# A change to a kernel

A Trainium2 kernel in raw Bass. Each change is traced through the code before it is run; then its result is given, and at the end why.

## The inputs

From the reference program:

~~~python
D_MODEL = 1024
BATCH = 1
SEQ = 512
DEPTH = 2
N_A_LAYERS = DEPTH // 2
N_B_LAYERS = DEPTH - N_A_LAYERS
PLE_DIM = 256
NORM_EPS = 1e-6
DN_HEADS = 8
DN_DK = 128
DN_DV = 128
DN_CONV = 4
DN_CHUNK = 64
DN_QK = DN_HEADS * DN_DK
DN_V = DN_HEADS * DN_DV
DN_IN = 2 * DN_QK + 2 * DN_V + 2 * DN_HEADS
DIL_CONFIGS = ((128, 1), (512, 4), (2048, 16))
N_ATT_GROUPS = len(DIL_CONFIGS)
HEAD_DIM = 128
Q_PER_GROUP = 4
KV_PER_GROUP = 2
Q_REP = Q_PER_GROUP // KV_PER_GROUP
ATT_BLOCK = 128
ALIBI_MAX = 8.0
Q_WIDTH = N_ATT_GROUPS * Q_PER_GROUP * HEAD_DIM
KV_WIDTH = N_ATT_GROUPS * 2 * KV_PER_GROUP * HEAD_DIM
ATT_OUT = Q_PER_GROUP * HEAD_DIM
MOE_GROUPS = 4
MOE_EXPERTS_PER_GROUP = 8
MOE_EXPERTS = MOE_GROUPS * MOE_EXPERTS_PER_GROUP
MOE_TOPK = 2
MOE_HIDDEN = 512
MOE_BLOCK = 128
kernel_name = 'yoco_deltanet_dilated_hmoe'
~~~

The reference program's inputs, by name, type and shape:

~~~text
x: float32 [1, 512, 1024]
p: float32 [2, 1, 512, 256]
a_norm: float32 [1, 1024]
a_w_in: float32 [1, 1024, 4112]
a_conv: float32 [1, 4, 3072]
a_A_log: float32 [1, 8]
a_dt_bias: float32 [1, 8]
a_o_norm: float32 [1, 128]
a_w_out: float32 [1, 1024, 1024]
kv_norm: float32 [1024]
w_kv: float32 [1024, 1536]
k_norm: float32 [3, 128]
b_norm: float32 [1, 1024]
b_w_q: float32 [1, 1024, 1536]
b_q_norm: float32 [1, 3, 128]
b_w_out: float32 [1, 512, 1024]
ffn_norm: float32 [2, 1024]
w_router_group: float32 [2, 1024, 4]
b_router_group: float32 [2, 4]
w_router_expert: float32 [2, 1024, 32]
b_router_expert: float32 [2, 32]
w1: float32 [2, 32, 1024, 512]
w3: float32 [2, 32, 1024, 512]
w2: float32 [2, 32, 512, 1024]
ple_norm: float32 [2, 1024]
w_ple_gate: float32 [2, 1024, 1024]
w_ple_proj: float32 [2, 256, 1024]
~~~

## The kernel

This version passes the check below. Parts that the changes do not touch are left out, as marked.

~~~python
from contextlib import ExitStack
import concourse.bass as bass
from concourse import mybir
import numpy as np
F32 = mybir.dt.float32
BF16 = mybir.dt.bfloat16
F32R = mybir.dt.float32r
I32 = mybir.dt.int32
ACT = mybir.ActivationFunctionType
ALU = mybir.AluOpType
AX = mybir.AxisListType
P = 128
D = 1024
SEQ = 512
NT = SEQ // P
# ... lines 16 to 19 left out
HEADS, DK = 8, 128
# ... lines 21 to 25 left out
EXPERTS = MG * ME
PAIRS = EXPERTS // 2
# ... lines 28 to 33 left out
RING = 6
def wait(eng, sem, value):
    if isinstance(value, int) and value <= 0:
        return
    eng.wait_ge(sem, value)
class Chain:
    def __init__(self, eng, sem, start=0):
        self.eng, self.sem, self.n, self.start = eng, sem, 0, start
# ... lines 42 to 50 left out
class Ring:
    def __init__(self, buf, landed):
        self.buf, self.landed = buf, landed
        self.free, self.takes = [None] * RING, [0] * RING
# ... lines 55 to 58 left out
    def arrived(self, pe, slot, i=0):
        pe.wait_ge(self.landed[slot], (self.takes[slot] + 1 + i) * 16)
    def taken(self, slot, sem, value):
        self.takes[slot] += 1
        self.free[slot] = (sem, value)
    def flat(self, slot, n=4096):
        return self.buf[:, slot, 0:n]
class Net:
    pass
def bcast(ap, axis, n):
    shape = list(ap.shape)
    shape.insert(axis, n)
    return ap.unsqueeze(axis).to_broadcast(shape)
PIECES, SLOTS_IN_RING = 6, 10
QUARTERS = 4
TURN = 5
GATE = 0
LOGITS, ODD = MG + EXPERTS, 64
def piece_slot(q, m):
    return (PIECES * q + m) % SLOTS_IN_RING, (PIECES * q + m) // SLOTS_IN_RING
# ... lines 79 to 81 left out
def slot_memory(k, slot):
    if slot < RING:
        return k.ring[:, slot, :]
    return k.ring2[:, slot - RING, :] if slot < RING + 2 else k.ring3[:, slot - RING - 2, :]
def pieces_in_slot(slot):
    return (PAIRS * PIECES - 1 - slot) // SLOTS_IN_RING + 1
def load_expert_pair(k, layer, pair, load):
    for m, w in enumerate((k.w1, k.w3, k.w2)):
        for half in range(2):
            load(2 * m + half, w[layer, half][bass.ds(pair, 1), :, :].rearrange("q p x -> (q p) x"))
def prefetch_experts(sp, k, layer, slots=range(RING)):
# ... lines 93 to 102 left out
def gate(k, layer, half):
# ... lines 104 to 107 left out
def embedded(k, layer, half):
    memory = (k.early_p, k.late_p)[half]
# ... lines 110 to 127 left out
def norm_scalar_rows(act, k, s, arrived=None, tiles=range(0, NT, 2)):
# ... lines 129 to 146 left out
def norm_vector_rows(dve, k, s, arrived=None, tiles=range(1, NT, 2)):
# ... lines 148 to 207 left out
PAIR = 2
def input_scalar(act, k, g):
# ... lines 210 to 218 left out
    for b in range(1, DC, 2):
        act.wait_ge(g.turned, b + 1)
        for c in chunks_of(b):
            last = act.activation(turned_into(k, b)[:, c % 2, :], turned_in(k, b)[:, c % 2, :], ACT.Copy,
                                  scale=k.g_a[:, c:c + 1])
# ... lines 224 to 246 left out
def turned_into(k, b):
    at = b // NT * PAIR * P
# ... lines 249 to 269 left out
        last = pe.matmul(k.bank[2 + j][part_of(j), :], k.w_ab[:, c, :], k.xnT[:, c, :], start=(c < PARTS),
                         stop=(c >= DC - PARTS), skip_group_check=True)
# ... lines 272 to 277 left out
        last = pe.matmul(k.bank[2][:, t * 2 * HEADS:(t + 1) * 2 * HEADS], k.by_gate[:, t * P:(t + 1) * P], k.folded[:, :],
                         start=True, stop=True)
    last.then_inc(g.ab, 1)
def gates_pool(pool, k, g):
    pool.memset(k.by_gate, 0.0).then_inc(g.cleared, 1)
    pool.wait_ge(g.consts, 32)
    first = k.ident[:, 0:2 * HEADS]
    for j in range(1, PARTS):
# ... lines 286 to 288 left out
        first = k.folded[:, :]
# ... lines 290 to 363 left out
     s.Z, s.Ts, s.kS, s.r, s.u, s.us, s.dS, s.St, s.o, s.osq, s.oss, s.ln_o, s.rn_o, s.og_step, s.og, s.low, s.olow, s.w_late) = (
# ... lines 365 to 393 left out
def delta(k, loads, following):
    g = gate_semaphores(k)
    done, added = k.sem("dn_done"), k.sem("dn_added")
    s = delta_semaphores(k)
    R = k.R
    bank = k.bank
# ... lines 400 to 408 left out
    low, high = slice(0, P // 2), slice(P // 2, P)
    sides = ((slice(0, P), slice(0, P)), (low, high))
    with nc_block(k) as block:
        @block.tensor
        def _(pe):
# ... lines 414 to 558 left out
            first = queries_keys(0)
# ... lines 560 to 590 left out
        def _(dve):
# ... lines 592 to 735 left out
        def _(act):
# ... lines 737 to 777 left out
            def root(h):
                act.wait_ge(s.oss, h + 1)
                act.activation(k.rnorm[:, 2, :], bank[2][:, :], ACT.Ln, bias=k.eps[:, 0:1],
                               scale=1.0 / DK).then_inc(s.ln_o, 1)
# ... lines 782 to 807 left out
        def _(pool):
# ... lines 809 to 815 left out
        def _(sp):
            per = P // BLOCK
            def weights(h, what):
                landed = (s.qk_landed, s.vz_landed)[what]
# ... lines 820 to 832 left out
            def scatter(group):
                sp.wait_ge(s.flipped, group + 1)
                for which, src in ((0, k.Tb), (1, k.Lb)):
                    for r in range(per):
# ... lines 837 to 839 left out
                        at = 64 * group + 16 * r
# ... lines 841 to 888 left out
    (s.proj, s.sq, s.sums, s.ln, s.rn, s.out, s.scaled, s.vproj, s.v, s.xh, s.xh_odd, s.xq, s.low) = (
        k.sem(f"{tag}_{name}") for name in
        ("proj", "sq", "sums", "ln", "rn", "out", "scaled", "vproj", "v", "xh", "xh_odd", "xq", "low"))
# ... lines 892 to 895 left out
     s.added) = (
# ... lines 897 to 909 left out
def root(act, k, s, n, bank):
# ... lines 911 to 915 left out
    act.activation(k.rnorm[:, n % 2, :], k.rnorm[:, n % 2, :], ACT.Exp, scale=-0.5).then_inc(s.rn, 1)
# ... lines 917 to 924 left out
        out, bank, rnorm = in_residues(out), residues(bank[:, :]), residues(rnorm)
    else:
        bank = bank[:, :]
    dve.scalar_tensor_tensor(out, bank, gain, rnorm, ALU.mult, ALU.mult).then_inc(s.out, 1)
class Keys:
# ... lines 930 to 936 left out
    def tensor(self, pe):
        k, s, bank = self.k, self.s, self.k.bank
        def sums(j):
            pe.wait_ge(s.low, j + 1)
# ... lines 941 to 986 left out
    def scalar(self, act):
        k, s, bank = self.k, self.s, self.k.bank
        act.activation(k.xn_last[:, HALF:], k.H[:, AHEAD, HALF:], ACT.Square, accum_out=k.ss[:, 0:1]).then_inc(s.ss, 1)
        act.wait_ge(s.var, 1)
        act.activation(k.std[:, AHEAD:NT], k.var[:, AHEAD:NT], ACT.Sqrt).then_inc(s.std, 1)
        act.wait_ge(s.rstd, 1)
        act.activation(k.xn_last[:, 0:HALF], k.H[:, AHEAD, 0:HALF], ACT.Copy, scale=k.rstd[:, AHEAD:NT]).then_inc(s.xn_odd, 1)
        act.wait_ge(s.turned, 2)
        for c in range(4):
            last = act.activation(k.xnT[:, 4 + c, AHEAD * P:], bank[7][:, c * P:(c + 1) * P], ACT.Copy,
                                  scale=k.g_kv[:, 4 + c:5 + c])
        last.then_inc(s.xnT_odd, 1)
        act.activation(k.xhT[:, 4:8, AHEAD * P:], bank[7][:, :].rearrange("p (c n) -> p c n", c=4),
                       ACT.Copy).then_inc(s.xh_odd, 1)
# ... lines 1001 to 1007 left out
        for c in range(DC):
            act.activation(k.xhT[:, c, :], k.xhT[:, c, :], ACT.Copy, scale=k.g_b[:, c:c + 1]).then_inc(s.xq, 1)
    def vector(self, dve):
        k, s, bank = self.k, self.s, self.k.bank
# ... lines 1012 to 1020 left out
        low = bank[6][:, :].rearrange("p (c n) -> p c n", c=4)
        dve.tensor_tensor(k.xnT[:, 0:4, AHEAD * P:], low, bcast(k.g_kv[:, 0:4], 2, P), ALU.mult).then_inc(s.xnT, 1)
        dve.tensor_copy(k.xhT[:, 0:4, AHEAD * P:], low).then_inc(s.xh, 1)
# ... lines 1024 to 1033 left out
def attention(k, preceding, load_out, following):
    kv, q, s = feature_semaphores(k, "kf"), feature_semaphores(k, "qf"), attend_semaphores(k)
    keys = Keys(k, kv)
    bank, R = k.bank, k.R
# ... lines 1038 to 1054 left out
    with nc_block(k) as block:
        @block.tensor
        def _(pe):
            def sums(n):
                pe.wait_ge(q.low, n + 1)
                wait(pe, q.ln, n)
# ... lines 1061 to 1079 left out
            def output(out, u, chunks, first, last):
                t, n = place(u)
                w = k.w_out_b
                for c in chunks:
                    ins = pe.matmul(out[:, :], k.aoT[:, c, t * P:(t + 1) * P], w[:, c, n * HALF:(n + 1) * HALF],
                                    start=(c == first), stop=(c == last), skip_group_check=True)
                    if c == last:
                        ins.then_inc(s.done, 1)
            def scores(b):
# ... lines 1089 to 1091 left out
                wait(pe, s.biased, 2 * b)
# ... lines 1093 to 1103 left out
            def combine(b):
# ... lines 1105 to 1108 left out
                wait(pe, s.out, b)
# ... lines 1110 to 1122 left out
            for b in range(-2, NB):
# ... lines 1124 to 1130 left out
                if unit >= 0:
# ... lines 1132 to 1137 left out
                    if unit >= 2:
                        pe.wait_ge(s.added, unit - 1)
# ... lines 1140 to 1150 left out
            for u in range(2 * NT):
                if u in (3, 4):
                    pe.wait_ge(s.added, EARLY_UNITS)
# ... lines 1154 to 1160 left out
        def _(dve):
# ... lines 1162 to 1186 left out
            def add(out_bank, u, times):
                t, n = place(u)
                out = k.H[:, t, n * HALF:(n + 1) * HALF]
                dve.wait_ge(s.done, times)
                if EARLY_UNITS < times <= 2 * EARLY_UNITS:
                    dve.wait_ge(s.added, u + 1)
                dve.tensor_tensor(out, out, out_bank[:, :], ALU.add).then_inc(s.added, 1)
# ... lines 1194 to 1199 left out
            for b in range(-2, NB):
                if 0 <= b + 1 < NB:
                    biased(b + 1)
                if b >= 0:
                    dve.wait_ge(s.turned, b + 1)
                    wait(dve, s.O, b)
# ... lines 1206 to 1218 left out
        def _(act):
# ... lines 1220 to 1229 left out
            for b in range(-2, NB):
                if b >= 0:
                    act.wait_ge(s.turned, b + 1)
                    wait(act, s.O, b)
                    act.activation(k.PTa, bank[TURNED][:, :], ACT.Copy).then_inc(s.PTa, 1)
# ... lines 1235 to 1238 left out
                if b >= 0:
                    act.wait_ge(s.O, b + 1)
                    act.activation(k.aoT[:, blocks[b][0], blocks[b][1]::4], bank[OUT][:, 0:P],
                                   ACT.Copy).then_inc(s.out, 1)
# ... lines 1243 to 1248 left out
        def _(pool):
# ... lines 1250 to 1254 left out
        def _(sp):
# ... lines 1256 to 1259 left out
def route_semaphores(k, layer):
    s = norm_semaphores(k, f"rt{layer}")
    (s.stored, s.tokens, s.logits, s.gdiff, s.gexp, s.ediff, s.eexp, s.chosen, s.ranks, s.most, s.steps, s.places,
     s.parts, s.extra, s.sums, s.cleared, s.both, s.even, s.odd, s.blank, s.p, s.product, s.kept) = (
        k.sem(f"rt{layer}_{name}") for name in
# ... lines 1265 to 1269 left out
        last = pe.matmul(out[:, :], memory.inputs[:, c, t * P:(t + 1) * P], memory.weights[:, c, :],
                         start=(c == 0), stop=(c == 1))
# ... lines 1272 to 1279 left out
def keep_half(act, k, s, tiles):
    for t in tiles:
        act.wait_ge(s.product, NT if t >= 2 else t + 1)
        act.activation(k.product[:, t, :], k.bank[product_bank(t)][:, :], ACT.Copy).then_inc(s.kept, 1)
EARLY_SECOND = 2
# ... lines 1285 to 1291 left out
def keep_second(act, k, s):
    act.wait_ge(s.parts, 1)
    for t in range(EARLY_SECOND):
        act.wait_ge(s.product, NT + t + 1)
        act.activation(k.y[:, t * HALF:(t + 1) * HALF], k.bank[early_bank(t)][:, :], ACT.Copy).then_inc(s.kept, 1)
# ... lines 1297 to 1300 left out
        last = pe.matmul(k.bank[c % 2][c % 2 * ODD:c % 2 * ODD + LOGITS, :], k.w_router[:, layer, c, :], k.xnT[:, c, :],
                         start=(c < 2), stop=(c >= DC - 2), skip_group_check=True)
# ... lines 1303 to 1318 left out
        last = pe.matmul(out, k.ones_b, k.M[:, u, :], start=(u == 0), stop=(u == NT - 1))
    last.then_inc(s.ranks, 1)
def route_scalar(act, k, s, layer):
# ... lines 1322 to 1329 left out
    for t in range(1, NT, 2):
        act.activation(k.xn[:, t, :], k.H[:, t, :], ACT.Copy, scale=k.rstd[:, t:t + 1]).then_inc(s.xn_odd, 1)
    act.wait_ge(s.sums, 1)
    act.wait_ge(s.cleared, 1)
    act.activation(k.by_expert[0:LOGITS, :], k.bank[0][0:LOGITS, :], ACT.Copy).then_inc(s.even, 1)
# ... lines 1335 to 1341 left out
def route_vector(dve, k, s, layer):
# ... lines 1343 to 1359 left out
    dve.tensor_copy(k.aux[:, :, :, 0:2], bcast(places, 2, PAIRS)).then_inc(s.places, 1)
# ... lines 1361 to 1367 left out
    dve.tensor_tensor(k.gd[:, :, :], gl, bcast(k.gm[:, :], 2, MG), ALU.subtract).then_inc(s.gdiff, 1)
# ... lines 1369 to 1386 left out
    dve.tensor_tensor(k.ed[:, :], k.m2[:, :], k.m1[:, :], ALU.subtract).then_inc(s.ediff, 1)
# ... lines 1388 to 1398 left out
def weigh_tokens(dve, k, s):
# ... lines 1400 to 1414 left out
    dve.tensor_tensor(parts[:, :, :, :, 2], weights, parts[:, :, :, :, 1], ALU.subtract).then_inc(s.parts, 1)
def count_passes(dve, k, s, layer):
# ... lines 1417 to 1421 left out
    dve.tensor_scalar(k.extra[:, layer:layer + 1], k.most_i[:, :], SLOTS.bit_length() - 1,
                      None, ALU.logical_shift_right).then_inc(s.extra, 1)
# ... lines 1424 to 1428 left out
def expert_semaphores(k, tag):
    s = Net()
    (s.slots, s.shift, s.ids, s.weighed, s.held, s.index, s.weight, s.weight_now, s.xg, s.xturned, s.xT, s.half0, s.half2,
     s.half4, s.h1, s.h3, s.silu, s.hidden, s.hidden_turned, s.hT, s.yps, s.high, s.low, s.Sb,
     s.spread, s.added, s.fetching, s.quarter, s.refilled) = (
         k.sem(f"{tag}_{name}") for name in
         ("slots", "shift", "ids", "weighed", "held", "index", "weight", "weight_now", "xg", "xturned", "xT", "half0", "half2",
          "half4", "h1", "h3", "silu", "hidden", "hidden_turned", "hT", "yps", "high", "low", "Sb",
          "spread", "added", "fetching", "quarter", "refilled"))
    s.last_landed = [k.sem(f"{tag}_last_landed{n}") for n in range(QUARTERS - 1)]
    return s
def build_slots(dve, k, s, pair, i, alone=False):
    if not alone:
        wait(dve, s.ids, i)
        wait(dve, s.weighed, i)
        wait(dve, s.shift, i)
# ... lines 1445 to 1449 left out
    dve.tensor_scalar(ranks, ranks, float(SLOTS), None, ALU.subtract).then_inc(s.shift, 1)
def identify_tokens(pe, k, s, pair, i, alone=False, bank=4):
    pe.wait_ge(s.slots, i + 1)
    if not alone and bank == 4:
        wait(pe, s.xT, 2 * i)
    for t in range(NT):
        last = pe.matmul(k.bank[bank][:, 0:2], k.slot1h[:, t, :],
                         k.aux[:, t, bass.ds(pair, 1), 0:2].rearrange("p q s -> p (q s)"),
                         start=(t == 0), stop=(t == NT - 1))
# ... lines 1459 to 1461 left out
        last = pe.matmul(k.bank[5][:, 0:6], k.slot1h[:, t, :],
                         k.aux[:, t, bass.ds(pair, 1), 2:8].rearrange("p q s -> p (q s)"),
                         start=(t == 0), stop=(t == NT - 1))
    last.then_inc(s.weighed, 1)
def place_slots(dve, k, s, pair, i, alone=False, bank=4):
# ... lines 1467 to 1470 left out
    if not alone:
        wait(dve, s.xg, 16 * i)
# ... lines 1473 to 1477 left out
        last = dve.tensor_reduce(k.slot_weight[half, bass.ds(pair, 1)], k.bank[5][half, 3 * e:3 * e + 3], AX.X, ALU.add)
    last.then_inc(s.weight, 1)
def fetch_rows(pool, k, s, layer, i, alone=False):
    pool.wait_ge(s.index, i + 1)
    if not alone:
        wait(pool, s.xturned, 2 * i)
    pool.sem_inc(s.fetching, 1)
    pool.indirect_dma_start(
        out=k.xg[:, :], out_offset=None, in_=k.rows[layer][:, :],
        in_offset=bass.IndirectOffsetOnAxis(ap=k.index[:, 0:1], axis=0),
        bounds_check=SEQ - 1, oob_is_err=False).then_inc(s.xg, 16)
# ... lines 1489 to 1495 left out
        last = pe.transpose(k.bank[4 + half][:, c * P:(c + 1) * P], k.xg[:, 4 * half + c::DC], k.ident)
# ... lines 1497 to 1503 left out
def hidden(dve, k, s, i):
    dve.wait_ge(s.silu, i + 1)
    dve.wait_ge(s.h3, i + 1)
    dve.tensor_tensor(k.h[:, :], k.h[:, :], k.bank[1][:, :], ALU.mult).then_inc(s.hidden, 1)
def parts_of(k, n):
    return [part[:, n * HALF:(n + 1) * HALF] for part in (k.high, k.low)]
def mark_tokens(dve, k, s, pair, i, alone=False):
    if not alone:
        wait(dve, s.high, 2 * i)
        wait(dve, s.spread, 8 * i)
    dve.wait_ge(s.weight, i + 1)
# ... lines 1515 to 1522 stand in the diff
                                 ALU.subtract).then_inc(s.low, 1)
def add_results(dve, k, s, i, js):
    for j in js:
        n, t = j // NT, j % NT
        dve.wait_ge(s.spread, 8 * i + j + 1)
        out = k.H[:, t, n * HALF:(n + 1) * HALF]
        dve.tensor_tensor(out, out, k.bank[6 + j % 2][:, :], ALU.add).then_inc(s.added, 1)
# ... lines 1530 to 1549 stand in the diff
def spread(pe, k, s, i, js, alone=False):
    for j in js:
        n, t = j // NT, j % NT
        if j == js[0]:
            pe.wait_ge(s.Sb, i + 1)
            pe.wait_ge(s.low, 2 * i + n + 1)
        if not alone or j >= 2:
            wait(pe, s.added, 8 * i + j - 1)
        for m, part in enumerate(parts_of(k, n)):
            last = pe.matmul(k.bank[6 + j % 2][:, :], k.Sb[:, t * P:(t + 1) * P], part, start=(m == 0), stop=(m == 1))
        last.then_inc(s.spread, 1)
def expert_up(pe, k, m, half, memory, out, done, arrived, each=None):
    if arrived:
        arrived(2 * m + half)
    w = memory(2 * m + half).rearrange("p (c e n) -> p c e n", e=2, c=DC // 2)
    for c in range(DC // 2):
        at = half * DC // 2 + c
        for e in range(2):
            last = pe.matmul(out[e * SLOTS:(e + 1) * SLOTS, :], k.xT[:, at, e * SLOTS:(e + 1) * SLOTS], w[:, c, e, :],
                             start=(at == 0), stop=(at == DC - 1))
        if each and c < DC // 2 - 1:
            last.then_inc(each, 1)
    last.then_inc(done, 1)
def expert_turn(pe, k, s, i):
    pe.wait_ge(s.hidden, i + 1)
    for c in range(FC):
        last = pe.transpose(k.bank[0][:, c * P:(c + 1) * P], k.h[:, c::FC], k.ident)
    last.then_inc(s.hidden_turned, 1)
def expert_down(pe, k, s, i, memory, arrived, alone=False):
    pe.wait_ge(s.hT, i + 1)
    if not alone:
        wait(pe, s.low, 2 * i)
    for c in range(FC):
        slot = 4 + c // 2
        if arrived and c % 2 == 0:
            arrived(slot)
        for n in range(2):
            last = down_product(pe, k, memory(slot), c, n)
            if c == FC - 1:
                last.then_inc(s.yps, 1)
        if c == 1:
            last.then_inc(s.half4, 1)
def down_product(pe, k, piece, c, n):
    w = quarter(piece, c % 2 * 2 + n).rearrange("p (e n) -> p e n", e=2)
    for e in range(2):
        last = pe.matmul(k.bank[2 + n][e * SLOTS:(e + 1) * SLOTS, :], k.hT[:, c, e * SLOTS:(e + 1) * SLOTS], w[:, e, :],
# ... lines 1596 to 1630 stand in the diff
SECOND_IDS = 7
def experts_tensor(pe, k, s, r, layer):
    R = k.R
    landed = landed_counts(k, layer)
    def pair(j, q, first=False, second=False, last=False):
        i = TURN * j + q
        memory = lambda m: slot_memory(k, piece_slot(q, m)[0])
        def arrived(m):
            if second and m == 4:
                pe.wait_ge(s.refilled, 16 * (QUARTERS - 1))
            slot, time = piece_slot(q, m)
            sem, base = landed[slot]
            pe.wait_ge(sem, j * (16 * TURN * PIECES // SLOTS_IN_RING) + (base + 16 * (time + 1)))
        if not (last or first):
# ... lines 1645 to 1647 left out
        expert_up(pe, k, 0, 0, memory, k.bank[0], s.half0, arrived, s.quarter if first else None)
        pe.wait_ge(s.xT, 2 * i + 2)
        if first:
            identify_weights(pe, k, s, i + 1, i + 1)
        expert_up(pe, k, 0, 1, memory, k.bank[0], s.h1, arrived)
        if first:
            pe.wait_ge(r.extra, 1)
            pe.wait_ge(r.kept, NT + EARLY_SECOND)
        else:
            spread(pe, k, s, i - 1, (0, 1))
        expert_up(pe, k, 1, 0, memory, k.bank[1], s.half2, arrived)
        if not first:
            spread(pe, k, s, i - 1, (2, 3))
        expert_up(pe, k, 1, 1, memory, k.bank[1], s.h3, arrived)
        if not first:
            spread(pe, k, s, i - 1, (4, 5))
        if not last:
            turn_rows(pe, k, s, i + 1, 0)
        expert_turn(pe, k, s, i)
        if not first:
# ... lines 1668 to 1674 stand in the diff
    early_second(pe, k, r)
    pe.wait_ge(r.parts, 1)
    identify_weights(pe, k, s, 0, 0)
    turn_rows(pe, k, s, 0, 0)
    turn_rows(pe, k, s, 0, 1)
    pe.wait_ge(r.kept, 3)
    identify_tokens(pe, k, s, 1, 1, bank=SECOND_IDS)
    turns = PAIRS // TURN
    for q in range(TURN):
        pair(0, q, first=(q == 0), second=(q == 1))
    with pe.Fori(1, turns) as j:
# ... lines 1686 to 1694 stand in the diff
            place_slots(dve, k, s, i + 1, i + 1)
        if not last:
            weigh_slots(dve, k, s, i + 1, i + 1)
        if not first:
            add_results(dve, k, s, i - 1, range(4))
        hidden(dve, k, s, i)
        if not first:
            add_results(dve, k, s, i - 1, (4, 5))
        if not last:
            evacuate_rows(dve, k, s, layer, i + 1, 0)
        if not first:
            add_results(dve, k, s, i - 1, (6, 7))
        mark_tokens(dve, k, s, i, i)
        if not last:
            evacuate_rows(dve, k, s, layer, i + 1, 1)
        if not (last or second_last):
# ... lines 1711 to 1721 stand in the diff
    weigh_tokens(dve, k, r)
    weigh_slots(dve, k, s, 0, 0)
    build_slots(dve, k, s, 1, 1)
    evacuate_rows(dve, k, s, layer, 0, 0)
    evacuate_rows(dve, k, s, layer, 0, 1)
    place_slots(dve, k, s, 1, 1, bank=SECOND_IDS)
    dve.wait_ge(r.tokens, 16)
    pair(0, first=True)
    with dve.Fori(1, PAIRS - 2) as i:
        pair(i)
# ... lines 1732 to 1740 stand in the diff
    fetch_rows(pool, k, s, layer, 0)
    with pool.Fori(1, PAIRS) as i:
        fetch_rows(pool, k, s, layer, i)
def ended(s, n):
    i, m = n // PIECES, n % PIECES
    return s.frees[m], (i + 1) * (2 if m == PIECES - 1 else 1)
def experts_loads(sp, k, s, r, layer):
    landed = [sem for sem, _ in landed_counts(k, layer)]
    def refill_first(m, src):
        if m == 4:
            slot = piece_slot(1, m)[0]
            for n in range(QUARTERS):
                if n < QUARTERS - 1:
                    sp.wait_ge(s.quarter, n + 1)
                else:
                    sp.wait_ge(*ended(s, 0))
                sp.dma_start(quarter(slot_memory(k, slot), n), quarter(src, n)).then_inc(
                    s.refilled if n < QUARTERS - 1 else landed[slot], 16)
    def load_last(m, src):
        if m == PIECES - 1:
            slot = piece_slot(0, m)[0]
            sem, count = ended(s, PAIRS * PIECES - 1 - SLOTS_IN_RING)
            sp.wait_ge(sem, count)
            for at, (c, n) in enumerate(LAST_ORDER):
                which = c % 2 * 2 + n
                sp.dma_start(quarter(slot_memory(k, slot), which), quarter(src, which)).then_inc(
                    s.last_landed[at] if at < QUARTERS - 1 else landed[slot], 16)
    def load_of(j, q, pieces=range(PIECES)):
        def load(m, src):
            if m not in pieces:
                return
            slot = piece_slot(q, m)[0]
            n = PIECES * q + m
            if j is not None and n >= SLOTS_IN_RING:
                sem, count = ended(s, n - SLOTS_IN_RING)
                sp.wait_ge(sem, j * (TURN * (2 if sem is s.yps else 1)) + count)
            elif j is not None:
                sem, count = ended(s, TURN * PIECES + n - SLOTS_IN_RING)
                sp.wait_ge(sem, (j - 1) * (TURN * (2 if sem is s.yps else 1)) + count)
            elif n >= SLOTS_IN_RING:
                sp.wait_ge(*ended(s, n - SLOTS_IN_RING))
            sp.dma_start(slot_memory(k, slot), src).then_inc(landed[slot], 16)
# ... lines 1783 to 1785 left out
    load_expert_pair(k, layer, 1, load_of(None, 1, (1,)))
    sp.wait_ge(r.logits, 1)
    sp.wait_ge(s.xg, 16)
    load_expert_pair(k, layer, 1, load_of(None, 1, (0,)))
    load_expert_pair(k, layer, 1, refill_first)
    load_expert_pair(k, layer, 1, load_of(None, 1, (5,)))
    for q in range(2, TURN):
        load_expert_pair(k, layer, q, load_of(None, q))
    with sp.Fori(1, PAIRS // TURN) as j:
        for q in range(TURN):
            load_expert_pair(k, layer, TURN * j + q, load_of(j, q))
# ... lines 1797 to 1806 stand in the diff
        if first:
# ... lines 1808 to 1852 stand in the diff
        from_p(pe, k, k.late_p, k.bank[4 + t], t)
AHEAD = NT - 1
def rows_ahead(k, t):
    return (k.xg[:, :], k.xT[:, :, :].rearrange("p c n -> p (c n)"), k.y[:, :])[t]
def turn_ahead(pe, k, a, chunks):
# ... lines 1858 to 1866 left out
def ahead_scalar(act, k, s, a, j):
    t = j // 2
    if j % 2 and t < AHEAD:
        if t == AHEAD - 1:
            load_sqrt_table(act, k)
        act.wait_ge(s.sum, j + 1)
        act.activation(rows_ahead(k, t), k.H[:, t, :], ACT.Square, accum_out=k.ss[:, t:t + 1]).then_inc(a.ss, 1)
        if t == AHEAD - 1:
            act.wait_ge(a.var, 1)
            act.activation(k.std[:, 0:AHEAD], k.var[:, 0:AHEAD], ACT.Sqrt).then_inc(a.std, 1)
            act.wait_ge(a.rstd, 1)
            act.activation(rows_ahead(k, 1), k.H[:, 1, :], ACT.Copy, scale=k.rstd[:, 1:2]).then_inc(a.xn_odd, 1)
            act.activation(k.scrap[:, :], k.eps, ACT.Sigmoid)
    if j == 2 * AHEAD:
        act.wait_ge(s.sum, j + 1)
        act.activation(k.product[:, 0, :], k.H[:, AHEAD, 0:HALF], ACT.Square, accum_out=k.ss[:, AHEAD:NT]).then_inc(a.ss, 1)
        for c in range(1, DC, 2):
            act.wait_ge(a.turned, c + 1)
            act.activation(k.xhT[:, c, 0:AHEAD * P], k.bank[2 + c % 4][:, 0:AHEAD * P], ACT.Copy).then_inc(a.xnT_odd, 1)
            act.wait_ge(a.xnT_odd, c // 2 + 1)
            act.activation(k.xnT[:, c, 0:AHEAD * P], k.xhT[:, c, 0:AHEAD * P], ACT.Copy, scale=k.g_kv[:, c:c + 1])
def ahead_vector(dve, k, s, a, j):
# ... lines 1889 to 1896 left out
    if j == 2 * AHEAD:
        for c in range(0, DC, 2):
            dve.wait_ge(a.turned, c + 1)
            dve.tensor_copy(k.xhT[:, c, 0:AHEAD * P], k.bank[2 + c % 4][:, 0:AHEAD * P]).then_inc(a.xnT, 1)
            dve.wait_ge(a.xnT, c // 2 + 1)
# ... lines 1902 to 1908 stand in the diff
        if j == 0:
            pe.wait_ge(s.gates, 16)
            norm_chunk(pe, s, DC - 4)
        elif j == 1:
            R.arrived(pe, GATE)
        else:
            pe.wait_ge(s.prod, j - 1)
        w = (k.ring3[:, 0, :], R.flat(GATE))[n].rearrange("p (c n) -> p c n", c=DC)
# ... lines 1917 to 1923 left out
        last.then_inc(s.gate, 1)
        if a and j == 2 * AHEAD:
            turn_ahead(pe, k, a, range(DC // 2))
    R.taken(GATE, s.gate, 2 * NT)
def embed_scalar(act, k, s, a, layer):
# ... lines 1929 to 1931 left out
    for j in range(2 * NT):
        act.wait_ge(s.gate, j + 1)
        if j >= 2:
            act.wait_ge(s.sum, j - 1)
        act.activation(k.sg[:, j % 2, :], k.bank[j % 2][:, :], ACT.Sigmoid,
                       scale=k.rstd[:, j // 2:j // 2 + 1]).then_inc(s.sig, 1)
# ... lines 1938 to 1941 left out
def embed_vector(dve, k, s, r, a, layer):
    for c in range(0, DC, 2):
        raw_chunk_vector(dve, k, s, c, k.g_ple[:, layer, :], 4)
    dve.wait_ge(r.kept, NT + EARLY_SECOND)
    for j in range(2 * NT):
        t, n = j // 2, j % 2
        dve.wait_ge(s.sig, j + 1)
        early = k.y[:, t * HALF:(t + 1) * HALF] if t < EARLY_SECOND else None
        product = k.product[:, t, :] if n == 0 else k.bank[4 + t][:, :] if early is None else early
        dve.tensor_tensor(k.sg[:, j % 2, :], k.sg[:, j % 2, :], product, ALU.mult).then_inc(s.prod, 1)
        dve.wait_ge(s.prod, j + 1)
        out = k.H[:, t, n * HALF:(n + 1) * HALF]
        dve.tensor_tensor(out, out, k.sg[:, j % 2, :], ALU.add).then_inc(s.sum, 1)
        if a:
            ahead_vector(dve, k, s, a, j)
def feed_forward(k, layer, following):
# ... lines 1958 to 1991 stand in the diff
            inverse_deviation(dve, k, e)
            embed_vector(dve, k, e, r, a, layer)
        @block.scalar
# ... lines 1995 to 2002 stand in the diff
                squares_scalar(act, k, e, t)
            deviation(act, k, e)
            embed_scalar(act, k, e, a, layer)
        @block.gpsimd
# ... lines 2007 to 2013 stand in the diff
                sp.dma_start(slot_memory(k, slot), src).then_inc(m.landed, 16)
            for dst, src in embedded(k, layer, 0):
                sp.dma_start(dst, src).then_inc(r.p, 16)
            sp.dma_start(k.early_second_p.weights, w_proj_half(k, layer, 1)).then_inc(r.p, 16)
            experts_loads(sp, k, s, r, layer)
            sp.wait_ge(*ended(s, PAIRS * PIECES - 7))
            for dst, src in embedded(k, layer, 1):
                sp.dma_start(dst, src).then_inc(e.p, 16)
            sp.wait_ge(*ended(s, PAIRS * PIECES - 8))
# ... lines 2023 to 2029 stand in the diff
                following(sp)
            else:
                for t in range(NT):
                    sp.wait_ge(e.sum, 2 * (t + 1))
                    sp.dma_start(k.out_t[:, t, :], k.H[:, t, :]).then_inc(k.s_out, 16)
# ... lines 2035 to 2045 left out
CONSTS = (("ident", P), ("ones", P), ("iota", SLOTS), ("first", EXPERTS), ("eps", 1), ("place", 2 * NT))
TRIANGLES = (("before", P), ("upto", P))
def host_constants():
    i = np.arange(P)
    t = {
        "ident": np.eye(P),
        "ones": np.ones((P, P)),
        "before": (i[:, None] < i[None, :]),
# ... lines 2054 to 2068 left out
def build(nc, t, out):
    with ExitStack() as ctx:
# ... lines 2071 to 2073 left out
        def sb(name, shape, dt=F32):
# ... lines 2075 to 2078 left out
        def sem(name):
            k.sems.append(nc.alloc_semaphore(name=name))
            return k.sems[-1]
        k.sem = sem
        k.bank = [ctx.enter_context(nc.psum_tensor(f"bank{i}", [P, HALF], F32)) for i in range(8)]
# ... lines 2084 to 2101 left out
        k.ident, k.ones, k.iota, k.first, k.eps, k.place = (
            k.consts[:, int(end) - n:int(end)] for (_, n), end in zip(CONSTS, ends))
# ... lines 2104 to 2118 left out
        k.extra = sb("extra", [P, 2], I32)
        k.s_out = k.sem("stored")
        k.R = Ring(k.ring, [k.sem(f"landed{i}") for i in range(RING)])
        k.landed_more = [k.sem(f"landed_more{i}") for i in range(SLOTS_IN_RING - RING)]
# ... lines 2123 to 2229 left out
        def load_first_query(sp):
            sp.dma_start(*group(t["b_w_q"][0], 0, 0)).then_inc(k.R.landed[0], 16)
        for layer in range(2):
# ... lines 2233 to 2252 left out
                k.weight_now = sb("weight_now", [P, 1])
# ... lines 2254 to 2259 left out
                k.Sb = sb("Sb", [P, SEQ], F32R)
                with phase():
                    early_weights = sb("early_weights", [P, 2, HALF])
                k.high, k.low = (sb(name, [P, D], F32R) for name in ("high", "low"))
# ... lines 2264 to 2339 left out
~~~

## The check

Each version is built for the chip and then run in the instruction-level simulator with its race detector on. The run must end, and the outputs must be finite and agree with the reference within bounds. A version can fail by a data race, a semaphore race, a deadlock, NaN or inf, wrong values, a read of memory that it has not written, or a refusal by the build. The simulator fills memory that was never written with NaN and refuses most reads of bytes that still belong to an earlier tile. The race detector takes semaphore waits and drains, with what follows from them, as order. Queue order serves between TensorE's matmuls and transposes, except in the row-tile case below; on another engine it does not order a compute instruction's write after an earlier compute instruction's read, whatever the distance. It also counts as data races, when nothing orders them, two engines on one PSUM bank and 32-partition quadrant, reads included; two matmuls from different row tiles of one tiling mode into one bank and quadrant; and two Pool instructions in which different Q7 cores both read or both write the same 16 partitions, the cores being counted from each operand's start partition. A wait on an engine's compute instruction covers its earlier compute instructions. Most reads of SBUF or PSUM bytes last written under another tensor's name are refused, padding included.

## Change 1, to the kernel above

~~~diff
--- before.py
+++ after.py
@@ -1515,8 +1515,8 @@
     dve.tensor_scalar(k.weight_now[:, :], k.slot_weight[:, bass.ds(pair, 1)], 1.0, None,
                       ALU.mult).then_inc(s.weight_now, 1)
     dve.tensor_scalar(k.Sb[:, :], k.token[:, :], k.held[:, bass.ds(pair, 1)], None, ALU.is_equal).then_inc(s.Sb, 1)
-def split_results(dve, k, s, i, ns=range(2)):
-    for n in ns:
+def split_results(dve, k, s, i):
+    for n in range(2):
         high, low = parts_of(k, n)
         dve.wait_ge(s.high, 2 * i + n + 1)
         dve.scalar_tensor_tensor(low, k.bank[2 + n][:, :], k.weight_now[:, 0:1], high, ALU.mult,
@@ -1530,20 +1530,24 @@
 def last_bank(j):
     return (0, 1, 2, 5, 3, 0, 1, 2)[j]
 LAST_BEFORE = {5: 1, 6: 2, 7: 3}
-def add_last(dve, k, s, i, js):
+def split_last(dve, k, last, n):
+    high, low = parts_of(k, n)
+    dve.wait_ge(last.high, n + 1)
+    dve.scalar_tensor_tensor(low, k.bank[2 + n][:, :], k.weight_now[:, 0:1], high, ALU.mult, ALU.subtract).then_inc(last.low, 1)
+def add_last(dve, k, s, js):
     for j in js:
         n, t = j // NT, j % NT
-        dve.wait_ge(s.spread, 8 * i + j + 1)
+        dve.wait_ge(s.spread, j + 1)
         out = k.H[:, t, n * HALF:(n + 1) * HALF]
         dve.tensor_tensor(out, out, k.bank[last_bank(j)][:, :], ALU.add).then_inc(s.added, 1)
-def spread_last(pe, k, s, i):
-    pe.wait_ge(s.Sb, i + 1)
+def spread_last(pe, k, s, marked):
+    pe.wait_ge(*marked)
     for j in range(2 * NT):
         n, t = j // NT, j % NT
         if t == 0:
-            pe.wait_ge(s.low, 2 * i + n + 1)
+            pe.wait_ge(s.low, n + 1)
         if j in LAST_BEFORE:
-            pe.wait_ge(s.added, 8 * i + LAST_BEFORE[j])
+            pe.wait_ge(s.added, LAST_BEFORE[j])
         for q, part in enumerate(parts_of(k, n)):
             last = pe.matmul(k.bank[last_bank(j)][:, :], k.Sb[:, t * P:(t + 1) * P], part, start=(q == 0), stop=(q == 1))
         last.then_inc(s.spread, 1)
@@ -1596,35 +1600,58 @@
                          start=(c == 0), stop=(c == FC - 1), skip_group_check=True)
     return last
 LAST_ORDER = ((2, 0), (3, 0), (2, 1), (3, 1))
-def expert_down_last(pe, k, s, i, memory, arrived):
-    pe.wait_ge(s.hT, i + 1)
-    wait(pe, s.low, 2 * i)
+def last_pieces_arrived(pe, k, s, layer):
+    landed = landed_counts(k, layer)
+    for m in (4, 5):
+        slot, time = piece_slot(0, m)
+        sem, base = landed[slot]
+        pe.wait_ge(sem, PAIRS // TURN * (16 * TURN * PIECES // SLOTS_IN_RING) + base + 16 * (time + 1))
+        for at in range(QUARTERS - 1):
+            if m == 5:
+                pe.wait_ge(s.last_landed[at], 16)
+def expert_down_last(pe, k, s, last_s, layer):
+    landed = landed_counts(k, layer)
+    def arrived(m):
+        slot, time = piece_slot(0, m)
+        sem, base = landed[slot]
+        pe.wait_ge(sem, PAIRS // TURN * (16 * TURN * PIECES // SLOTS_IN_RING) + base + 16 * (time + 1))
+    pe.wait_ge(s.hT, PAIRS)
+    pe.wait_ge(s.low, 2 * (PAIRS - 1))
     arrived(4)
     for c in range(2):
         for n in range(2):
-            last = down_product(pe, k, memory(4), c, n)
-    last.then_inc(s.half4, 1)
+            last = down_product(pe, k, slot_memory(k, 4), c, n)
+    last.then_inc(last_s.half4, 1)
     for at, (c, n) in enumerate(LAST_ORDER):
         if at < QUARTERS - 1:
             pe.wait_ge(s.last_landed[at], 16)
         else:
             arrived(5)
-        last = down_product(pe, k, memory(5), c, n)
+        last = down_product(pe, k, slot_memory(k, 5), c, n)
         if c == FC - 1:
-            last.then_inc(s.yps, 1)
-def expert_scalar(act, k, s, i, alone=False):
-    before = (lambda sem, value: None) if alone else (lambda sem, value: wait(act, sem, value))
+            last.then_inc(last_s.yps, 1)
+def activate_hidden(act, k, s, i, alone=False):
     act.wait_ge(s.h1, i + 1)
-    before(s.hidden_turned, i)
+    if not alone:
+        wait(act, s.hidden_turned, i)
     act.activation(k.h[:, :], k.bank[0][:, :], ACT.Silu).then_inc(s.silu, 1)
     act.wait_ge(s.hidden_turned, i + 1)
     act.activation(k.hT[:, :, :], k.bank[0][:, :].rearrange("p (c n) -> p c n", c=FC), ACT.Copy).then_inc(s.hT, 1)
+def scale_results(act, k, s, i, alone=False):
     act.wait_ge(s.weight_now, i + 1)
-    before(s.low, 2 * i)
-    before(s.spread, 8 * i)
+    if not alone:
+        wait(act, s.low, 2 * i)
+        wait(act, s.spread, 8 * i)
     for n in range(2):
         act.wait_ge(s.yps, 2 * i + n + 1)
         act.activation(parts_of(k, n)[0], k.bank[2 + n][:, :], ACT.Copy, scale=k.weight_now[:, 0:1]).then_inc(s.high, 1)
+def scale_last(act, k, s, last):
+    act.wait_ge(s.weight_now, PAIRS)
+    act.wait_ge(s.low, 2 * (PAIRS - 1))
+    act.wait_ge(s.spread, 8 * (PAIRS - 1))
+    for n in range(2):
+        act.wait_ge(last.yps, n + 1)
+        act.activation(parts_of(k, n)[0], k.bank[2 + n][:, :], ACT.Copy, scale=k.weight_now[:, 0:1]).then_inc(last.high, 1)
 def landed_counts(k, layer):
     return [(k.R.landed[slot], 16 * k.R.takes[slot]) for slot in range(RING)] + [
         (k.landed_more[n], layer * 16 * pieces_in_slot(RING + n)) for n in range(SLOTS_IN_RING - RING)]
@@ -1668,7 +1695,8 @@
             spread(pe, k, s, i - 1, (6, 7))
         if not last:
             turn_rows(pe, k, s, i + 1, 1)
-        (expert_down_last if last else expert_down)(pe, k, s, i, memory, arrived)
+        if not last:
+            expert_down(pe, k, s, i, memory, arrived)
     pe.wait_ge(r.places, 1)
     identify_tokens(pe, k, s, 0, 0)
     first_half(pe, k, r, (3,))
@@ -1686,9 +1714,6 @@
         for q in range(TURN):
             pair(j, q)
     pair(turns, 0, last=True)
-    for slot in range(RING):
-        R.takes[slot] += pieces_in_slot(slot)
-        R.free[slot] = ended(s, SLOTS_IN_RING * (pieces_in_slot(slot) - 1) + slot)
 def experts_vector(dve, k, s, r, layer):
     def pair(i, first=False, second_last=False, last=False):
         if not (first or last):
@@ -1711,11 +1736,6 @@
             build_slots(dve, k, s, i + 2, i + 2)
         if not last:
             split_results(dve, k, s, i)
-            return
-        split_results(dve, k, s, i, (0,))
-        add_last(dve, k, s, i, (0,))
-        split_results(dve, k, s, i, (1,))
-        add_last(dve, k, s, i, range(1, 2 * NT))
     build_slots(dve, k, s, 0, 0)
     place_slots(dve, k, s, 0, 0)
     count_passes(dve, k, r, layer)
@@ -1732,9 +1752,12 @@
     pair(PAIRS - 2, second_last=True)
     pair(PAIRS - 1, last=True)
 def experts_scalar(act, k, s):
-    expert_scalar(act, k, s, 0)
-    with act.Fori(1, PAIRS) as i:
-        expert_scalar(act, k, s, i)
+    activate_hidden(act, k, s, 0)
+    scale_results(act, k, s, 0)
+    with act.Fori(1, PAIRS - 1) as i:
+        activate_hidden(act, k, s, i)
+        scale_results(act, k, s, i)
+    activate_hidden(act, k, s, PAIRS - 1)
 def experts_fetch(pool, k, s, r, layer):
     pool.wait_ge(r.stored, 16 * NT)
     pool.wait_ge(r.blank, 1)
@@ -1797,10 +1820,15 @@
     load_expert_pair(k, layer, PAIRS - 1, load_of(PAIRS // TURN, 0, range(PIECES - 1)))
     load_expert_pair(k, layer, PAIRS - 1, load_last)
 def more_semaphores(k, layer):
-    s = expert_semaphores(k, f"my{layer}")
+    s = Net()
     s.landed, s.done, s.reloaded = (k.sem(f"my{layer}_{name}") for name in ("landed", "done", "reloaded"))
     return s
-def more_experts(eng, k, s, r, layer, body, first=None, then=None):
+def last_semaphores(k, layer):
+    s = Net()
+    s.half4, s.yps, s.high, s.low, s.spread, s.added = (
+        k.sem(f"ml{layer}_{name}") for name in ("half4", "yps", "high", "low", "spread", "added"))
+    return s
+def more_experts(eng, k, m, r, layer, body, first=None, then=None):
     eng.wait_ge(r.extra, 1)
     extra = eng.value_load(k.extra[0:1, layer:layer + 1], min_val=0, max_val=SEQ // SLOTS - 1)
     with eng.If(extra > 0):
@@ -1808,45 +1836,50 @@
             first()
         with eng.Fori(0, extra) as p:
             with eng.Fori(0, PAIRS) as pair:
-                i = p * PAIRS + pair
-                eng.wait_ge(s.done, i + 1)
-                body(i, pair)
+                n = p * PAIRS + pair
+                eng.wait_ge(m.done, n + 1)
+                body(n, PAIRS + n, pair)
+        eng.wait_ge(m.done, extra * PAIRS + 1)
         if then:
-            eng.wait_ge(s.done, extra * PAIRS + 1)
             then()
-def more_tensor(pe, k, s, i, pair):
+def more_tensor(pe, k, s, m, n, i, pair):
+    memory = lambda piece: slot_memory(k, piece)
+    expert_down(pe, k, s, i - 1, memory, None, alone=True)
+    spread(pe, k, s, i - 1, range(NT), alone=True)
+    spread(pe, k, s, i - 1, range(NT, 2 * NT), alone=True)
     identify_tokens(pe, k, s, pair, i, alone=True)
     identify_weights(pe, k, s, pair, i)
     turn_rows(pe, k, s, i, 0)
     turn_rows(pe, k, s, i, 1)
-    pe.wait_ge(s.landed, (i + 1) * (16 * RING))
+    pe.wait_ge(m.landed, (n + 1) * (16 * RING))
     pe.wait_ge(s.xT, 2 * i + 2)
-    memory = lambda m: slot_memory(k, m)
     expert_up(pe, k, 0, 0, memory, k.bank[0], s.half0, None)
     expert_up(pe, k, 0, 1, memory, k.bank[0], s.h1, None)
     expert_up(pe, k, 1, 0, memory, k.bank[1], s.half2, None)
     expert_up(pe, k, 1, 1, memory, k.bank[1], s.h3, None)
     expert_turn(pe, k, s, i)
-    expert_down(pe, k, s, i, memory, None, alone=True)
-    spread(pe, k, s, i, range(NT), alone=True)
-    spread(pe, k, s, i, range(NT, 2 * NT), alone=True)
-def more_vector(dve, k, s, layer, i, pair):
+def more_vector(dve, k, s, m, layer, i, pair):
+    split_results(dve, k, s, i - 1)
+    add_results(dve, k, s, i - 1, range(2 * NT))
+    dve.wait_ge(s.shift, i)
     build_slots(dve, k, s, pair, i, alone=True)
     place_slots(dve, k, s, pair, i, alone=True)
     weigh_slots(dve, k, s, pair, i)
     evacuate_rows(dve, k, s, layer, i, 0)
     evacuate_rows(dve, k, s, layer, i, 1)
+    hidden(dve, k, s, i)
     mark_tokens(dve, k, s, pair, i, alone=True)
-    hidden(dve, k, s, i)
-    split_results(dve, k, s, i)
-    add_results(dve, k, s, i, range(2 * NT))
     dve.wait_ge(s.shift, i + 1)
-    dve.wait_ge(s.added, 8 * i + 8)
-    dve.sem_inc(s.done, 1)
+    dve.wait_ge(s.Sb, i + 1)
+    dve.wait_ge(s.hT, i + 1)
+    dve.sem_inc(m.done, 1)
+def more_scalar(act, k, s, i):
+    scale_results(act, k, s, i - 1, alone=True)
+    activate_hidden(act, k, s, i, alone=True)
 def embed_semaphores(k, layer):
     s = norm_semaphores(k, f"pe{layer}")
-    (s.gate, s.sig, s.prod, s.sum, s.p, s.gates, s.settled) = (
-        k.sem(f"pe{layer}_{name}") for name in ("gate", "sig", "prod", "sum", "p", "gates", "settled"))
+    (s.gate, s.sig, s.prod, s.sum, s.p, s.gates) = (
+        k.sem(f"pe{layer}_{name}") for name in ("gate", "sig", "prod", "sum", "p", "gates"))
     return s
 def second_half(pe, k, tiles):
     for t in tiles:
@@ -1902,7 +1935,6 @@
             dve.tensor_scalar(k.xnT[:, c, 0:AHEAD * P], k.xhT[:, c, 0:AHEAD * P], k.g_kv[:, c:c + 1], None, ALU.mult)
 def embed_tensor(pe, k, s, a):
     R = k.R
-    pe.wait_ge(s.settled, 1)
     turn_residual(pe, k, s, 4)
     for j in range(2 * NT):
         t, n = j // 2, j % 2
@@ -1958,34 +1990,45 @@
     r = route_semaphores(k, layer)
     s = expert_semaphores(k, f"mx{layer}")
     m = more_semaphores(k, layer)
+    last = last_semaphores(k, layer)
+    R = k.R
     e = embed_semaphores(k, layer)
     a = norm_semaphores(k, "ahead") if layer == 0 else None
     s.frees = (s.half0, s.h1, s.half2, s.h3, s.half4, s.yps)
-    settled = [(s.added, 8 * (PAIRS - 1) + NT + t + 1) for t in range(NT)]
+    settled = [(last.added, NT + t + 1) for t in range(NT)]
     by_scalar, by_vector = (0, 1, 2), (3,)
     with nc_block(k) as block:
         @block.tensor
         def _(pe):
             route_tensor(pe, k, r, layer)
             experts_tensor(pe, k, s, r, layer)
-            s.gate_landed = (k.R.landed[GATE], (k.R.takes[GATE] + 1) * 16)
+            s.gate_landed = (R.landed[GATE], (R.takes[GATE] + pieces_in_slot(GATE) + 1) * 16)
+            more_experts(pe, k, m, r, layer, lambda n, i, pair: more_tensor(pe, k, s, m, n, i, pair),
+                         first=lambda: last_pieces_arrived(pe, k, s, layer), then=lambda: pe.wait_ge(m.reloaded, 16))
+            expert_down_last(pe, k, s, last, layer)
+            for slot in range(RING):
+                R.takes[slot] += pieces_in_slot(slot)
+                R.free[slot] = ended(s, SLOTS_IN_RING * (pieces_in_slot(slot) - 1) + slot)
+            R.free[4], R.free[5] = (last.half4, 1), (last.yps, 2)
             pe.wait_ge(s.added, 8 * (PAIRS - 1))
-            spread_last(pe, k, s, PAIRS - 1)
+            spread_last(pe, k, last, (s.Sb, PAIRS))
             pe.wait_ge(e.p, 16 * 2)
             second_half(pe, k, range(EARLY_SECOND, NT))
-            def again():
-                pe.wait_ge(m.reloaded, 16)
-                second_half(pe, k, range(EARLY_SECOND, NT))
-            more_experts(pe, k, m, r, layer, lambda i, pair: more_tensor(pe, k, m, i, pair), then=again)
+            pe.wait_ge(last.added, 2 * NT)
             embed_tensor(pe, k, e, a)
         @block.vector
         def _(dve):
             route_vector(dve, k, r, layer)
             experts_vector(dve, k, s, r, layer)
-            dve.wait_ge(s.added, 8 * PAIRS)
-            dve.sem_inc(m.done, 1)
-            more_experts(dve, k, m, r, layer, lambda i, pair: more_vector(dve, k, m, layer, i, pair))
-            dve.sem_inc(e.settled, 1)
+            def ready():
+                dve.wait_ge(s.Sb, PAIRS)
+                dve.wait_ge(s.hT, PAIRS)
+                dve.sem_inc(m.done, 1)
+            more_experts(dve, k, m, r, layer, lambda n, i, pair: more_vector(dve, k, s, m, layer, i, pair), first=ready)
+            split_last(dve, k, last, 0)
+            add_last(dve, k, last, (0,))
+            split_last(dve, k, last, 1)
+            add_last(dve, k, last, range(1, 2 * NT))
             for t in by_vector:
                 squares_vector(dve, k, e, t)
             variance(dve, k, e, len(by_scalar), len(by_vector))
@@ -1995,8 +2038,8 @@
         def _(act):
             route_scalar(act, k, r, layer)
             experts_scalar(act, k, s)
-            more_experts(act, k, m, r, layer, lambda i, pair: expert_scalar(act, k, m, i, alone=True),
-                         then=lambda: act.activation(k.h[:, 0:1], k.eps, ACT.Sqrt))
+            more_experts(act, k, m, r, layer, lambda n, i, pair: more_scalar(act, k, s, i))
+            scale_last(act, k, s, last)
             load_sqrt_table(act, k)
             for t in by_scalar:
                 act.wait_ge(*settled[t])
@@ -2007,7 +2050,7 @@
         def _(pool):
             route_pool(pool, k, r)
             experts_fetch(pool, k, s, r, layer)
-            more_experts(pool, k, m, r, layer, lambda i, pair: fetch_rows(pool, k, m, layer, i, alone=True))
+            more_experts(pool, k, m, r, layer, lambda n, i, pair: fetch_rows(pool, k, s, layer, i, alone=True))
         @block.sync
         def _(sp):
             def more(slot, src):
@@ -2023,7 +2066,10 @@
             sp.dma_start(*gate(k, layer, 0)).then_inc(e.gates, 16)
             sp.wait_ge(*ended(s, (PAIRS - 1) * PIECES + GATE))
             sp.dma_start(*gate(k, layer, 1)).then_inc(k.R.landed[GATE], 16)
-            more_experts(sp, k, m, r, layer, lambda i, pair: load_expert_pair(k, layer, pair, more),
+            def load_more(n, i, pair):
+                sp.wait_ge(s.yps, 2 * i)
+                load_expert_pair(k, layer, pair, more)
+            more_experts(sp, k, m, r, layer, load_more,
                          first=lambda: sp.wait_ge(*s.gate_landed),
                          then=lambda: sp.dma_start(*gate(k, layer, 1)).then_inc(m.reloaded, 16))
             if following:
~~~

### Trace

1. Hunks in order.
 - `split_results` loses `ns`.
 - `split_last`, `add_last` and `spread_last` move to a `last` semaphore net and count from 0. Banks 2, 3 and `last_bank` are unchanged.
 - `last_pieces_arrived` is new. `expert_down_last` loses its `memory`/`arrived` arguments. `expert_scalar` becomes `activate_hidden` and `scale_results`, and `scale_last` is new.
 - `pair(last)` on PE drops the down product. The `R.takes`/`R.free` update moves to `feed_forward`.
 - The DVE last pair stops after `mark_tokens`. The ACT loop ends at PAIRS-2 plus one `activate_hidden`.
 - `more_experts` keeps counting on `s` with i = PAIRS + n. Its body does down, spread and add of i-1, then up of i. All engines wait for `m.done` at `extra * PAIRS + 1`.
 - `e.settled` is removed, and `pe.wait_ge(last.added, 2 * NT)` is added.
 - On DVE, `dve.wait_ge(s.added, 8 * PAIRS)`, the unconditional `m.done` increment and the `e.settled` increment go. `ready`, `split_last` and `add_last` come in.
 - SP gains `load_more` with `sp.wait_ge(s.yps, 2 * i)`.

2. Does the last pair find its weights? PAIRS = 16 and TURN = 5, so the last pair is (j=3, q=0). Pieces 4 and 5 lie in slots 4 and 5. `arrived(4)` asks 3·48 + base + 16 = base + 160, and slot 4 holds (95-4)//10+1 = 10 pieces, which is 160. For slot 5, one quarter lands on `landed[5]` and three on `last_landed`; all four are waited on. `R.takes` is still unbumped when `landed_counts` is read, so the base is right.

3. Is the gate count still right? `s.gate_landed` is now takes + 10 + 1, taken before the bump. Formerly it was (takes+10)+1. The two are equal.

4. Does SP wait on an increment that moved? `ended` at 96-7 = 89 is i=14, m=5: `s.yps` 30, still given by pair 14. At 88 it is `half4` 15. At 85 it is `h1` 15. At 90 it is `half0` 16, from the last pair's first up product. `R.free[4]` and `R.free[5]` are replaced by `last.half4` 1 and `last.yps` 2, each incremented once or twice in `expert_down_last`. No wait is left starving.

5. Banks 2 and 3 with extra = 0. `expert_down_last` waits `s.low` 30, so pair 14's splits have read them. `scale_last` waits `weight_now` 16, `s.low` 30 and `s.spread` 120, then `last.yps` 1 and 2. `split_last` waits `last.high` n+1. PE's `spread_last` waits `s.Sb` 16 and `last.low` n+1, and `s.added` 120 stands in front of it.
 Bank 0 (j=0) was read by ACT's hT copy, covered by `s.hT` 16. Bank 1 was read by `hidden`, covered by `s.hidden`. Bank 2 (j=2) comes after `last.low` 1. Bank 5 was read by the DVE evacuation and weighing, all before `s.Sb` 16. Bank 3 (j=4) comes after `last.low` 2. Reuses at j=5, 6 and 7 wait `last.added` 1, 2 and 3. These are in order.

6. `add_last` reads and writes H, which pair 14's adds wrote on the same engine. Its order comes from `dve.wait_ge(s.spread, j + 1)`, where PE waited `s.added` 120 before spreading. So that read-after-write on VectorE passes through a semaphore.

7. Extra passes, n=0, i=16. `ready` waits `s.Sb` 16 and `s.hT` 16, which also cover pair 14's adds and splits as earlier DVE instructions. `expert_down(15, alone)` may then write banks 2 and 3, and the spread may write banks 6 and 7.
 `mark_tokens` rewrites `weight_now` and `Sb`. The split's reads of `weight_now` are covered because the adds wait `s.spread`, whose PE matmuls waited `s.low`. SP overwrites slots 0-5 after `s.yps` 32. At n=1, `m.done` 2 follows `s.Sb` 17 and `s.hT` 17, repeating the same cover. At the end, `m.done` = extra·16 + 1 matches the final wait. Helper lines left out (`identify_weights`, `turn_rows`, `weigh_slots`) are not judged.

8. What went with the removed waits? On PE, `e.settled` is replaced by `last.added` 8 before `embed_tensor`, which is equal in force. On ACT, `settled[t]` = (`last.added`, 5+t) stands before each square, for t = 0, 1, 2.
 On DVE, the removed `dve.wait_ge(s.added, 8 * PAIRS)` had stood between the last adds and `for t in by_vector: squares_vector(dve, k, e, t)`, with `by_vector` = (3,).

9. Is that DVE order restored? The new tail is `add_last(dve, k, last, range(1, 2 * NT))`. Its j=7 gives n=1, t=3: it writes `k.H[:, 3, 512:1024]` and increments `last.added` to 8. The next DVE line with extra = 0 or above is `squares_vector(dve, k, e, 3)`, which is given tile 3 of H.
 Between them the printed code has no wait on `last.added`. The last DVE wait is `dve.wait_ge(s.spread, 8)` before the j=7 add, and it cannot cover that add. For j=3 (the first half of tile 3) PE's `LAST_BEFORE` waits reach only `last.added` 3, meaning adds j=0..2, so that write is uncovered too.

10. Could queue order serve? The Trainium skill's VectorE page states that the DRAIN between operations does not make a same-engine read-after-write safe, and that a following op can read a tile's tail stale without a semaphore. The check grants queue order to TensorE only. The surrounding code agrees: `dve.wait_ge(s.prod, j + 1)` stands between a DVE write of `k.sg` and its DVE read.

11. Could `squares_vector` wait inside? Its body is left out. It receives only `k`, `e` and `t`, not `last`. ACT's squares, the other early source on `e`, follow `last.added` 7 at most, not 8. The caller-side wait on the ACT twin suggests the helper does not wait for its rows.

12. Ranking. The unordered read of `k.H[:, 3, :]` by the DVE square, straight after the DVE adds that write it, lies on every schedule and does not depend on `extra`. Nothing else found comes earlier. The forecast is a data race on SBUF tile 3 of H, with some doubt left by the unseen helper body.

Verdict before the run: it fails with a data race (chance of passing: 20 in 100).

### Result

The version failed with a data race.

~~~text
RaceCondition: Single-core race (core 0)
READ(H_2) without proper synchronization with prior op WRITE(H_2) which is DVE instruction #766, but this READ is only synchronized with DVE instructions through #765.
Prior Instruction I-5630 : DVE TensorTensor wait:S[ml0_spread]>=4 out=[dt.float32@H_2_set+3072:[[4096, 128], [1, 512]]] in=[dt.float32@H_2_set+3072:[[4096, 128], [1, 512]], dt.float32@bank5_set:[[512, 128], [1, 512]]] op=AluOpType.add  update:S[ml0_added]++1
Current Instruction I-5639 : DVE TENSOR_TENSOR_REDUCE out=[dt.float32@ring2_3_set+7168:[[8192, 128], [1, 1024]], dt.float32@ss_16_set+3:[[4, 128], [1, 1]]] in=[dt.float32@H_2_set+3072:[[4096, 128], [1, 1024]], dt.float32@H_2_set+3072:[[4096, 128], [1, 1024]], 0, 1] isa_opcode=174 verify=True op_name=TENSOR_TENSOR_REDUCE rd1_en=True subdim=0 shape=CustomDveShape.TTSS imm2=0.0 row=1 perf_max=0 stateful=False 
~~~

## Trying a fix

Step 9 found it. Prior WRITE #766 waits ml0_spread>=4 and reads bank5: `add_last` with j=3, at H offset 3072. READ I-5639, the t=3 square, is covered only through #765, j=2. A repair by a wait on `last.added` must await all eight increments.

~~~diff
--- before.py
+++ after.py
@@ -2030,4 +2030,5 @@
             split_last(dve, k, last, 1)
             add_last(dve, k, last, range(1, 2 * NT))
+            dve.wait_ge(last.added, 2 * NT)
             for t in by_vector:
                 squares_vector(dve, k, e, t)
~~~

The eight last adds each increment `last.added` once, so the wait for `2 * NT` is met exactly and orders both halves of tile 3 before the square, with or without extra passes. Each add depends only on spreads that never wait for the square, so no deadlock arises. The remaining risk is a second fault in the reordered extra passes, where several helper bodies are unseen; the printed `m.done` chain appears to cover them. Chance of passing: 85 in 100.

The patched version passed the check.

The run confirms that one wait for `last.added` 8 between the last adds and the square of tile 3 ends the fault, and that the build accepts the other moved waits, and the simulator those on the paths that it ran; no chip ran the patched version. It cures the fault and keeps the whole change. It orders nothing that the square does not need, since the add for j=7 writes that tile too. The wait could equally stand inside the `by_vector` loop.

## Why change 1 failed

The rule comes from the check's terms and from the Trainium skill's VectorE page: on VectorE a read after a write of the same SBUF bytes needs a semaphore wait or, by the check's terms, a drain. Before the change, `dve.wait_ge(s.added, 8 * PAIRS)` supplied it.

The effect on a chip was not run. That page measured stale reads for back-to-back forms; here four adds follow j=3, and the square reaches j=7's half only after 512 elements, so harm is unclear.

The trace in hindsight. Step 9 decided it, and step 8 had already named the removed wait.

Step 11 rested on the left-out body of `squares_vector`; the message settles that doubt, since no wait there covers #766. Step 7 left `identify_weights`, `turn_rows` and `weigh_slots` unjudged; the patched version passed with their calls as change 1 placed them. No second fault showed.

To carry over. When a removed wait stood between an engine's writes and its own later read of the same SBUF bytes, count which of those writes the remaining waits and drains reach, including what another engine had waited for; on VectorE, queue order does not make that read safe.
